# A change to a kernel

A Trainium2 kernel in Tile for eight cores. Each change is traced through the code before it is run; then its result is given, and at the end why.

## The inputs

From the reference program:

~~~python
D_MODEL = 1024
BATCH = 1
SEQ = 2048
DEPTH = 2
GRID_W = 64
CTX_LEN = 256
N_MIXERS = 2
N_A = (DEPTH + 1) // 2
N_B = DEPTH // 2
N_HEADS = 8
NOPE_DIM = 128
ROPE_DIM = 64
V_DIM = 128
Q_LORA = 384
KV_LORA = 256
ATTN_W = N_HEADS * V_DIM
MLA_IN = Q_LORA + KV_LORA + ROPE_DIM + ATTN_W
ROPE_BASE = 10000.0
Q_BLOCK = 128
CONV_W = D_MODEL
CONV_K = 31
CONV_PAD = CONV_K // 2
EPS = 1e-6
kernel_name = "hybrid_mla_conformer_prefix_dit"
_drawn_inputs = setup_float32
def setup_float32(seed: int = 0) -> dict:
    key = jax.random.key(0)
    ks = iter(jax.random.split(key, 32))
    f32 = jnp.float32
    def nrm(shape, scale):
        return jax.random.normal(next(ks), shape, f32) * scale
    d = D_MODEL
    return {
        "x": nrm((BATCH, SEQ, d), 1.0),
        "c": nrm((BATCH, d), 1.0),
        "ctx": nrm((BATCH, CTX_LEN, d), 1.0),
        "c_ctx": nrm((d,), 1.0),
        "w_mod": nrm((DEPTH, d, 3 * d), 0.3 * d ** -0.5),
        "b_mod": nrm((DEPTH, 3 * d), 0.01),
        "g_pre": 1.0 + nrm((DEPTH, d), 0.02),
        "g_post": 1.0 + nrm((DEPTH, d), 0.02),
        "mla_w_in": nrm((N_A, d, MLA_IN), d ** -0.5),
        "mla_g_q": 1.0 + nrm((N_A, Q_LORA), 0.02),
        "mla_w_uq": nrm((N_A, Q_LORA, N_HEADS * (NOPE_DIM + ROPE_DIM)), Q_LORA ** -0.5),
        "mla_g_kv": 1.0 + nrm((N_A, KV_LORA), 0.02),
        "mla_w_ukv": nrm((N_A, KV_LORA, N_HEADS * (NOPE_DIM + V_DIM)), KV_LORA ** -0.5),
        "mla_w_o": nrm((N_A, ATTN_W, d), ATTN_W ** -0.5),
        "cv_w_in": nrm((N_B, d, 3 * CONV_W), d ** -0.5),
        "cv_w_dw": nrm((N_B, CONV_K, 1, CONV_W), CONV_K ** -0.5),
        "cv_b_dw": nrm((N_B, CONV_W), 0.01),
        "cv_g_ln": 1.0 + nrm((N_B, CONV_W), 0.02),
        "cv_b_ln": nrm((N_B, CONV_W), 0.01),
        "cv_w_o": nrm((N_B, CONV_W, d), CONV_W ** -0.5),
    }
def setup_float32(seed=0):
    import zlib
    import numpy as np
    out = dict(_drawn_inputs(seed))
    spreads = {}
    factors = {'ctx': 5.01,
     'c_ctx': 3.106,
     'b_mod': 3.262,
     'g_pre': 8.0,
     'g_post': 8.0,
     'mla_g_q': 8.0,
     'mla_g_kv': 8.0,
     'cv_b_dw': 46.778,
     'cv_g_ln': 35.909,
     'cv_b_ln': 64.0}
    for name, (base, spread) in spreads.items():
        noise = np.random.default_rng([zlib.crc32(name.encode()), seed]).standard_normal(out[name].shape)
        drawn = base * np.exp(spread * noise) if base else spread * noise
        out[name] = __import__('jax').numpy.asarray(drawn.astype(out[name].dtype))
    for name, factor in factors.items():
        out[name] = (out[name] * factor).astype(out[name].dtype)
    return out
def setup_inputs():
    return {k: jnp.asarray(v).astype(jnp.bfloat16) for k, v in setup_float32(0).items()}
~~~

## The kernel

This version passes the check below. Parts that the changes do not touch are left out, as marked.

~~~python
import math
import numpy as np
import concourse.bass as bass
from concourse import mybir
from concourse.libnrt import PhysicalAddress
from concourse.replica_groups import get_dma_mask_from_physical, logical_to_physical_core_id
ACT = mybir.ActivationFunctionType
ALU = mybir.AluOpType
AX = mybir.AxisListType
BF = mybir.dt.bfloat16
F16 = mybir.dt.float16
F32 = mybir.dt.float32
CORES = ("core_a", "core_b", "hbm")
GROUPS = [list(range(8))]
EPS = 1e-6
NT = 320
def input_shard_spec():
    return {
        "ctx": (None, CORES, None),
        "w_mod": (None, None, CORES),
        "b_mod": (None, CORES),
        "mla_w_uq": (None, None, CORES),
        "mla_w_ukv": (None, None, CORES),
    }
def phys_of(logical, node):
    return PhysicalAddress.from_phys(logical_to_physical_core_id(logical, node), node_id=node)
def _rope_tables():
    half = 32
    freqs = (1.0 / (10000.0 ** (np.arange(0, half, 2, dtype=np.float32) / half))).astype(np.float32)
    t = np.arange(2048)
    rows = (t // 64).astype(np.float32)
    cols = (t % 64).astype(np.float32)
    ar = rows[None, :] * freqs[:, None]
    ac = cols[None, :] * freqs[:, None]
    cos = np.concatenate([np.cos(ar), np.cos(ar), np.cos(ac), np.cos(ac)], 0)
    sin = np.concatenate([-np.sin(ar), np.sin(ar), -np.sin(ac), np.sin(ac)], 0)
    return np.concatenate([cos, sin], 0).astype(np.float16)
def kernel(tc, ins, outs):
# ... lines 39 to 56 left out
    u_dram = nc.dram_tensor("u_scratch", [1024, 288], F16, kind="Internal")
    wd_dram = nc.dram_tensor("wd_scratch", [1024, 32], BF, kind="Internal")
    pool_cm = tc.sbuf_pool(name="sb", bufs=1)
    psum_cm = tc.psum_pool(name="ps", bufs=1)
    with pool_cm as sb, psum_cm as ps:
        cur = [0]
        def alloc(shape, dt, name, at=None):
            n = mybir.dt.size(dt)
            for s in shape[1:]:
                n *= s
            n = (n + 31) // 32 * 32
            if at is None:
                off = cur[0]
                cur[0] += n
            else:
                off = at[0]
                at[0] += n
            return sb.tile(shape, dt, name=name, offset=off)
        banks = [ps.tile([128, 512], F32, name=f"bank{i}") for i in range(8)]
        ident = alloc([128, 128], F16, "ident")
        identb = alloc([128, 128], BF, "identb")
        ones = alloc([128, 128], BF, "ones")
        emat = alloc([128, 128], F16, "emat")
        i32m = alloc([128, 32], F16, "i32m")
        maskt = alloc([128, 32], F16, "maskt")
        eps = alloc([128, 1], F32, "eps")
        vecs = alloc([128, 56], F32, "vecs")
        mall0 = alloc([128, 8, 6], F32, "mall0")
# ... lines 85 to 88 left out
        gp1 = alloc([1, 1024], BF, "gp1")
        gg1bc = alloc([128, 1024], F16, "gg1bc")
        xT = alloc([128, 8, NT], BF, "xT")
        sg = alloc([128, 8, 288], F16, "sg")
        wo = alloc([128, 8, 1024], BF, "wo")
        cwo = alloc([128, 8, 1024], BF, "cwo")
        r_x = [cur[0] - 16384]
        xin2 = alloc([128, 3, 1024], BF, "xin2", r_x)
        wc = alloc([128, 256, 32], F16, "wc")
        osend = alloc([128, 8, 288], F16, "osend")
        ot = alloc([128, 8, 288], F16, "ot")
        small = alloc([128, 64], F32, "small")
        sxx = alloc([128, 288], F32, "sxx")
        r1 = [cur[0]]
        win = alloc([128, 8, 704], BF, "win", r1)
        wm0 = alloc([128, 8, 384], BF, "wm0", r1)
        wm1 = alloc([128, 8, 384], BF, "wm1", r1)
        wkr = alloc([128, 8, 128], BF, "wkr", r1)
        r1b = [cur[0]]
        cwin = alloc([128, 8, 2048], BF, "cwin", r1b)
        r1g = [max(r1[0], r1b[0])]
        r1h = [r1g[0]]
        wing = alloc([128, 8, 1024], BF, "wing", r1g)
        cwing = alloc([128, 8, 1024], BF, "cwing", r1h)
        r1_end = r1g[0]
        r2_start = r1_end
        r2 = [r2_start]
        kvall = alloc([128, 3, 8, 288], F16, "kvall", r2)
        cqall = alloc([128, 3, 8, 256], F16, "cqall", r2)
# ... lines 118 to 141 left out
        on = [alloc([128, 128], F16, f"on{i}", r2b) for i in range(2)]
        mx = [alloc([128, 8], F32, f"mx{i}", r2b) for i in range(4)]
        r2a = [max(r2f[0], r2b[0])]
        uq = alloc([128, 3, 256], BF, "uq", r2a)
        ukv = alloc([128, 2, 256], BF, "ukv", r2a)
# ... lines 147 to 150 left out
        tq = alloc([128, 2048], F16, "tq", r2a)
        r2c = [r2_start]
        og = alloc([128, 8, 288], F16, "og", r2c)
        yg = alloc([128, 8, 288], F16, "yg", r2c)
        ysq = alloc([128, 4, 288], BF, "ysq", r2c)
        yg2 = alloc([128, 4, 288], BF, "yg2", r2c)
        xy = alloc([128, 4, 288], BF, "xy", r2c)
        x1 = alloc([128, 8, 288], F16, "x1", r2c)
        h1 = alloc([128, 8, 288], F16, "h1", r2c)
        rsy = alloc([128, 288], F16, "rsy", r2c)
        rs1 = alloc([128, 288], F16, "rs1", r2c)
        lny = alloc([128, 288], F32, "lny", r2c)
        s1t = alloc([128, 288], F32, "s1t", r2c)
        x1tok = alloc([128, 2, 1024], F16, "x1tok", r2c)
        usb = alloc([128, 8, 288], F16, "usb", r2c)
        usig = alloc([128, 2, 288], F16, "usig", r2c)
        ush = alloc([128, 3, 4, 264], F16, "ush", r2c)
        gs = alloc([128, 8, 256], F16, "gs", r2c)
        cT = alloc([128, 8, 256], F16, "cT", r2c)
        csq = alloc([128, 8, 256], BF, "csq", r2c)
        mu = alloc([128, 256], F32, "mu", r2c)
        mu16 = alloc([128, 256], F16, "mu16", r2c)
        var = alloc([128, 256], F32, "var", r2c)
        rl = alloc([128, 256], F16, "rl", r2c)
        z = alloc([128, 8, 256], F16, "z", r2c)
        dg = alloc([128, 8, 128], BF, "dg", r2c)
        yf = alloc([128, 2, 1024], F16, "yf", r2c)
        outsb = alloc([128, 2, 1024], BF, "outsb", r2c)
        r2d = [r1[0] * 0 + cur[0]]
        every = [alloc([128, 8, 1024], BF, f"every{t}", r2d) for t in range(2)]
        E_ = mybir.EngineType
        order_cm = tc.manual_schedule(engines={E_.PE, E_.DVE, E_.Activation, E_.SP, E_.Pool})
        with order_cm:
            pid = nc.sync.partition_id()
            xd = ins["x"][0]
            nc.scalar.preload_act_table_set("silu_and_others")
            nc.sync.dma_start(out=xin[:, 0, :], in_=xd[bass.ds(pid * 256, 128), :])
            nc.sync.dma_start(out=xin[:, 1, :], in_=xd[bass.ds(pid * 256 + 128, 128), :])
            nc.scalar.dma_start(out=cvec[:, 0, :], in_=ins["c"][0].rearrange("(p k) -> p k", p=128))
            nc.scalar.dma_start(out=cvec[:, 1, :], in_=ins["c_ctx"].rearrange("(p k) -> p k", p=128))
            nc.scalar.dma_start(out=xin[32:64, 2, :], in_=ins["ctx"][0])
            nc.sync.dma_start(out=xin[0:16, 2, :], in_=xd[bass.ds((pid * 256 + 2032) % 2048, 16), :])
            nc.sync.dma_start(out=xin[16:32, 2, :], in_=xd[bass.ds((pid * 256 + 256) % 2048, 16), :])
            nc.sync.dma_start(out=wm0[:], in_=ins["w_mod"][0].rearrange("(p k) n -> p k n", p=128))
            nc.scalar.dma_start(out=ident[:], in_=eye_d[:, :])
            nc.gpsimd.dma_start(out=vrow[0:8, :], in_=ins["g_pre"][0].rearrange("(k n) -> k n", n=128))
            nc.gpsimd.dma_start(out=bmt[:], in_=ins["b_mod"][:, :].unsqueeze(0))
            for i, ap in enumerate([ins["g_pre"][1], ins["g_post"][0], ins["cv_b_dw"][0], ins["cv_g_ln"][0], ins["cv_b_ln"][0]]):
                nc.gpsimd.dma_start(out=vrow[8 * i + 8:8 * i + 16, :], in_=ap.rearrange("(k n) -> k n", n=128))
            nc.gpsimd.dma_start(out=vrow[48:51, :], in_=ins["mla_g_q"][0].rearrange("(k n) -> k n", n=128))
            nc.gpsimd.dma_start(out=vrow[51:53, :], in_=ins["mla_g_kv"][0].rearrange("(k n) -> k n", n=128))
            nc.vector.memset(ones[:], 1.0)
            nc.vector.memset(eps[:], EPS)
            nc.vector.memset(small[:, 0:3], 1024.0)
            nc.vector.memset(v[:, :, 128:129], 1.0)
            nc.vector.memset(wdT[:], 0.0)
            nc.vector.memset(osend[:, 0, 0:16], 0.0)
            nc.vector.memset(osend[:, 7, 16:32], 0.0)
            w = ins["mla_w_in"][0].rearrange("(k p) n -> p k n", p=128)
            nc.sync.dma_start(out=win[:, 0:4, :], in_=w[:, 0:4, 0:704])
            nc.sync.dma_start(out=tk[:], in_=tk_d[bass.ds(pid, 1), :, :].rearrange("o p n -> p (o n)"))
            nc.sync.dma_start(out=emat[:], in_=e_d[:, :])
            nc.scalar.activation(csil[:].rearrange("p k s -> p s k"), cvec[:], ACT.Silu)
            nc.scalar.preload_act_table_set("natural_log_exp_and_others")
            mps = banks[7]
            def modulation(l, wm, ns):
                for i in range(3):
                    o = mps[:, i * 2:i * 2 + ns]
                    for k in range(8):
                        nc.tensor.matmul(o, lhsT=wm[:, k, 128 * i:128 * i + 128], rhs=csil[:, k, 0:ns], start=k == 0, stop=False)
                    nc.tensor.matmul(o, lhsT=bmt[0:1, l, 128 * i:128 * i + 128], rhs=ones[0:1, 0:ns], start=False, stop=True)
            def gather(dst, src, pattern):
                with tc.collective(replica_groups=GROUPS, shared_outs=[dst], sems=1) as cc:
                    (recv,) = cc.sems
                    inc = cc.remote_dma_broadcast_einops(dst, src, remote_sem=recv, repeat=pattern)
                    cc.wait_inc(recv, inc, acquire=[dst])
            def rstd(out, src, tmp, n):
                nc.scalar.activation(tmp, src, ACT.Ln, bias=eps[0:tmp.shape[0], :], scale=1.0 / n)
                nc.scalar.activation(out, tmp, ACT.Exp, scale=-0.5)
            nc.scalar.activation(xn[:, 0, :].bitcast(BF), xin[:, 0, :], ACT.Square, accum_out=small[:, 0:1])
            nc.vector.tensor_copy(identb[:], ident[:])
            nc.vector.tensor_tensor_reduce(xn[:, 1, :].bitcast(BF), xin[:, 1, :], xin[:, 1, :], 1.0, 0.0, ALU.mult, ALU.add, small[:, 1:2])
            nc.scalar.activation(xn[0:64, 2, :].bitcast(BF), xin[0:64, 2, :], ACT.Square, accum_out=small[0:64, 2:3])
            rstd(small[:, 8:11], small[:, 0:3], small[:, 4:7], 1024)
            modulation(0, wm0, 2)
            nc.vector.tensor_copy(msend0[:], mps[:, 0:6])
            for t in range(3):
                np_ = 128 if t < 2 else 64
                nc.vector.tensor_scalar(xn[0:np_, t, :], xin[0:np_, t, :], small[0:np_, 8 + t:9 + t], None, op0=ALU.mult)
            gather(mall0[:], msend0[:], "R p f -> S p R f")
            nc.gpsimd.memset(win[0:1, 4, 0:1], 0.0)
# ... lines 242 to 269 left out
            def rotate(eng, wt, s0, d0):
                src = wt[:, :, s0:s0 + 64].rearrange("p k (a b i) -> p k a b i", a=2, b=2)
                dst = wt[:, :, d0:d0 + 64].rearrange("p k (a b i) -> p k a b i", a=2, b=2)
                return src, dst
# ... lines 274 to 306 left out
            def gate_mm(m):
                gp = banks[4 + m % 4][:, 0:288]
                for k in range(8):
                    nc.tensor.matmul(gp, lhsT=wing[:, k, 128 * m:128 * m + 128], rhs=h[:, k, 0:288], start=k == 0, stop=k == 7)
                return gp
            def gate_act(m):
                nc.scalar.activation(sg[:, m, :], banks[4 + m % 4][:, 0:288], ACT.Silu)
# ... lines 314 to 338 left out
            SC = 1.0 / math.sqrt(192.0)
# ... lines 340 to 355 left out
            def queries(i, bks):
                c0 = 512 * i
                for c in range(3):
                    nc.tensor.matmul(bks[0][:], lhsT=uq[:, c, 0:128], rhs=cq_f[:, c, c0:c0 + 512], start=c == 0, stop=c == 2)
                nc.scalar.activation(qn[:, c0:c0 + 512], bks[0][:], ACT.Copy, scale=SC)
                for c in range(3):
                    nc.tensor.matmul(bks[1][:], lhsT=uq[:, c, 128:256], rhs=cq_f[:, c, c0:c0 + 512], start=c == 0, stop=c == 2)
                nc.vector.tensor_tensor(qr[:, c0:c0 + 512], bks[1][:], tq[:, c0:c0 + 512], op=ALU.mult)
# ... lines 364 to 370 left out
            def chunk(i, j, use):
                c0, n = kchunks[j]
                bk = banks[ring[0] % 7]
                ring[0] += 1
                use.append(bk)
                qs = slice(128 * i, 128 * i + 128)
                nc.tensor.matmul(bk[:, 0:n], lhsT=qn[:, qs], rhs=kn[:, c0:c0 + n], start=True, stop=False)
                nc.tensor.matmul(bk[:, 0:n], lhsT=qr[:, qs], rhs=kr[:, c0:c0 + n], start=False, stop=True)
                nc.vector.reduce_max(mx[i % 4][:, j:j + 1], bk[:, 0:n], axis=AX.X)
            def values(i, c_lo, c_hi):
                pt = ptr[i % 3]
                for c in range(c_lo, c_hi):
                    nc.tensor.matmul(obank[:, 0:129], lhsT=pt[:, c, :], rhs=v[:, c, :], start=c == 0, stop=c == 17)
                if c_hi == 18:
                    m = mx[i % 4]
                    m = mx[i % 4]
                    nc.vector.reciprocal(m[:, 6:7], obank[:, 128:129])
                    nc.vector.tensor_scalar(on[i % 2][:], obank[:, 0:128], m[:, 6:7], None, op0=ALU.mult)
            def turn(t, otp=otp):
                nc.tensor.transpose(otp, on[t % 2][:], ident[:])
                r, o = t // 2, 32 + 128 * (t % 2)
                nc.vector.tensor_copy(osend[:, r, o:o + 128], otp)
                if t % 2 == 1 and r < 7:
                    nc.gpsimd.tensor_copy(osend[:, r + 1, 0:16], osend[:, r, 272:288])
                if t % 2 == 0 and r > 0:
                    nc.gpsimd.tensor_copy(osend[:, r - 1, 16:32], osend[:, r, 32:48])
# ... lines 397 to 412 left out
            def softmax(i, use):
                p = pt_[i % 2]
                for (c0, n), bk in zip(kchunks, use):
                    nc.scalar.activation(p[:, c0:c0 + n], bk[:, 0:n], ACT.Exp, bias=mx[i % 4][:, 5:6])
                if i < 15:
                    nc.sync.dma_start_transpose(out=ptr[i % 3][:], in_=p[:])
                    nc.sync.dma_start(out=cwin[:, i // 2, 1024 * (i % 2):1024 * (i % 2) + 1024], in_=cw[:, i // 2, 1024 * (i % 2):1024 * (i % 2) + 1024])
                    if i % 2 == 1:
                        nc.sync.dma_start(out=wo[:, i // 2, :], in_=wow[:, i // 2, :])
            def ring_pair():
                ring[0] += 2
                return [banks[(ring[0] - 2) % 7], banks[(ring[0] - 1) % 7]]
# ... lines 425 to 450 left out
            nc.sync.dma_start(out=wo[:, 7, :], in_=wow[:, 7, :])
            nc.sync.dma_start(out=xin2[:, 0:2, :], in_=xd[bass.ds(pid * 256, 256), :].rearrange("(t p) n -> p t n", p=128))
            nc.sync.dma_start(out=xin2[0:16, 2, :], in_=xd[bass.ds((pid * 256 + 2032) % 2048, 16), :])
            nc.sync.dma_start(out=xin2[16:32, 2, :], in_=xd[bass.ds((pid * 256 + 256) % 2048, 16), :])
            def flip(j):
                c0, n = kchunks[j]
                bk = banks[ring[0] % 7][:].bitcast(F16)
                ring[0] += 1
                for c in range(n // 128):
                    nc.tensor.transpose(bk[:, 128 * c:128 * c + 128], pt_[1][:, c0 + 128 * c:c0 + 128 * c + 128], ident[:])
                nc.vector.tensor_copy(ptr[15 % 3][:, c0 // 128:(c0 + n) // 128, :], bk[:, 0:n].rearrange("p (c q) -> p c q", q=128))
            def gate_late(m):
                gp = banks[ring[0] % 7][:, 0:288]
                ring[0] += 1
                for k in range(8):
                    nc.tensor.matmul(gp, lhsT=wing[:, k, 128 * m:128 * m + 128], rhs=h[:, k, 0:288], start=k == 0, stop=k == 7)
                nc.scalar.activation(sg[:, m, :], gp, ACT.Silu)
            def values_late(t, bk):
                for c in range(18):
                    nc.tensor.matmul(bk[:, 0:129], lhsT=ptr[t % 3][:, c, :], rhs=v[:, c, :], start=c == 0, stop=c == 17)
                m = mx[t % 4]
                nc.vector.reciprocal(m[:, 6:7], bk[:, 128:129])
                nc.vector.tensor_scalar(on[t % 2][:], bk[:, 0:128], m[:, 6:7], None, op0=ALU.mult)
            gate_late(4)
            values(13, 0, 18)
            flip(0)
            flip(1)
            turn(13)
            gate_late(5)
            flip(2)
            flip(3)
            flip(4)
            late = ring_pair()
            values_late(15, late[0])
            values_late(14, late[1])
            turn(15)
            turn(14, late[0][:].bitcast(F16)[:, 512:640])
            gate_late(6)
            gate_late(7)
            nc.scalar.preload_act_table_set("natural_log_exp_and_others")
            for t in range(3):
                np_ = 128 if t < 2 else 32
                xb = banks[t][:].bitcast(BF)
                for k in range(8):
                    nc.tensor.transpose(xb[:, k * np_:(k + 1) * np_], xin2[0:np_, t, 128 * k:128 * k + 128], identb[0:np_, 0:np_])
                pv = xb[:, 0:8 * np_].rearrange("p (k n) -> p k n", k=8)
                if t < 2:
                    nc.vector.tensor_copy(xT[:, :, 32 + 128 * t:160 + 128 * t], pv)
                else:
                    nc.vector.tensor_copy(xT[:, :, 0:32], pv)
            with tc.collective(replica_groups=GROUPS, shared_outs=[ot[:], mall1[:]], sems=2) as cc:
                ra, rb = cc.sems
                ia = cc.remote_dma_broadcast_einops(ot[:], osend[:], remote_sem=ra, rearrange="R p S f -> S p R f")
                ib = cc.remote_dma_broadcast_einops(mall1[:], msend1[:], remote_sem=rb, repeat="R p f -> S p R f")
                cc.wait_inc(ra, ia, acquire=[ot[:]])
                cc.wait_inc(rb, ib, acquire=[mall1[:]])
            nc.gpsimd.memset(cwing[0:1, 0, 0:1], 0.0)
            nc.gpsimd.memset(cwo[0:1, 0, 0:1], 0.0)
            nc.sync.dma_start(out=cwing[:], in_=cw[:, :, 2048:3072])
            nc.sync.dma_start(out=cwo[:], in_=ins["cv_w_o"][0].rearrange("(k p) n -> p k n", p=128))
            for k in range(8):
                nc.vector.tensor_tensor(og[:, k, :], ot[:, k, :], sg[:, k, :], op=ALU.mult)
            sy, sxy, syy = (banks[i][:, 0:288] for i in (5, 6, 7))
            sq8 = pt_[0][:].bitcast(BF).rearrange("p (k n) -> p k n", k=8)
            def y_mm(ms, k):
                for m in ms:
                    nc.tensor.matmul(banks[m % 4][:, 0:288], lhsT=wo[:, k, 128 * m:128 * m + 128], rhs=og[:, k, :], start=k == 0, stop=k == 7)
            def y_out(m):
                yp = banks[m % 4][:, 0:288]
                nc.scalar.activation(ysq[:, m % 4, :], yp, ACT.Square)
                nc.vector.tensor_scalar(yg[:, m, :], yp, gg0[:, m:m + 1], None, op0=ALU.mult)
                nc.scalar.activation(yg2[:, m % 4, :], yg[:, m, :], ACT.Square)
                nc.vector.tensor_tensor(xy[:, m % 4, :], yg[:, m, :], xT[:, m, 0:288], op=ALU.mult)
            def y_sum(m):
                for o, t in ((sy, ysq), (sxy, xy), (syy, yg2)):
                    nc.tensor.matmul(o, lhsT=ones[:], rhs=t[:, m % 4, :], start=m == 0, stop=m == 7)
# ... lines 527 to 554 left out
            def yr_step(k):
                nc.vector.tensor_tensor(yg[:, k:k + 2, :], yg[:, k:k + 2, :], rsy[:].unsqueeze(1).to_broadcast([128, 2, 288]), op=ALU.mult)
            def x1_step(k):
                nc.vector.tensor_tensor(x1[:, k:k + 2, :], yg[:, k:k + 2, :], xT[:, k:k + 2, 0:288], op=ALU.add)
            def og_step(k):
                nc.vector.tensor_tensor(og[:, k, :], x1[:, k, :], rs1[:], op=ALU.mult)
            nc.vector.tensor_tensor(s1t[:], syy, rsy[:], op=ALU.mult)
            yr_step(0)
            nc.vector.scalar_tensor_tensor(s1t[:], sxy, 2.0, s1t[:], op0=ALU.mult, op1=ALU.add)
            nc.vector.tensor_tensor(s1t[:], s1t[:], rsy[:], op=ALU.mult)
            nc.vector.tensor_tensor(s1t[:], s1t[:], sxx[:], op=ALU.add)
            nc.vector.tensor_scalar(s1t[:], s1t[:], 0.0, None, op0=ALU.max)
            x1_step(0)
            yr_step(2)
# ... lines 569 to 571 left out
            x1_step(4)
            rstd(rs1[:], s1t[:], lny[:], 1024)
            nc.scalar.preload_act_table_set("silu_and_others")
            og_step(0)
            og_step(1)
            x1_step(6)
            for k in range(8):
                if k < 3:
                    nc.vector.tensor_scalar(h1[:, k, :], og[:, k, :], a1[:, k:k + 1], m1c[:, k:k + 1], op0=ALU.mult, op1=ALU.add)
                else:
                    nc.scalar.activation(h1[:, k, :], og[:, k, :], ACT.Identity, bias=m1c[:, k:k + 1], scale=a1[:, k:k + 1])
                if k < 6:
                    og_step(k + 2)
            def ba_mm(m, k):
                nc.tensor.matmul(banks[2 * (m % 2)][:, 0:288], lhsT=cwin[:, k, 1024 + 128 * m:1152 + 128 * m], rhs=h1[:, k, :], start=k == 0, stop=k == 7)
                nc.tensor.matmul(banks[2 * (m % 2) + 1][:, 0:288], lhsT=cwin[:, k, 128 * m:128 * m + 128], rhs=h1[:, k, :], start=k == 0, stop=k == 7)
            def ba_out(m):
                b1 = banks[2 * (m % 2)][:, 0:288]
                b0 = banks[2 * (m % 2) + 1][:, 0:288]
                th = usig[:, m % 2, :]
                nc.scalar.activation(th, b1, ACT.Tanh, scale=0.5)
                nc.vector.scalar_tensor_tensor(usb[:, m, 16:272], th[:, 32:288], 1.0, b0[:, 32:288], op0=ALU.add, op1=ALU.mult)
                nc.vector.scalar_tensor_tensor(usb[:, m, 0:16], th[:, 0:16], 1.0, b0[:, 0:16], op0=ALU.add, op1=ALU.mult)
                nc.vector.scalar_tensor_tensor(usb[:, m, 272:288], th[:, 16:32], 1.0, b0[:, 16:32], op0=ALU.add, op1=ALU.mult)
                ends = usb[:, m, :].rearrange("p (a b) -> p a b", b=16)[:, 0:18:17, :]
                nc.vector.tensor_tensor(ends, ends, maskt[:].rearrange("p (a b) -> p a b", b=16), op=ALU.mult)
                dr = u_dram[128 * m:128 * m + 128, :]
                nc.sync.dma_start(out=dr, in_=usb[:, m, :])
                for s in range(4):
                    nc.sync.dma_start(out=ush[32 * s:32 * s + 32, m % 3, :, 0:263], in_=dr.rearrange("(g c) n -> c g n", c=32)[:, :, 8 * s + 1:8 * s + 264])
            def conv(m):
                cp = banks[4][:, 0:256]
                for j in range(8):
                    for g in range(4):
                        nc.tensor.matmul(cp[32 * g:32 * g + 32, :], lhsT=wc[:, (m * 4 + g) * 8 + j, :], rhs=ush[:, m % 3, g, j:j + 256], start=j == 0, stop=j == 7, tile_position=(0, 32 * g))
                nc.scalar.activation(cT[:, m, :], cp, ACT.Identity, bias=B_DW[:, m:m + 1])
                nc.scalar.activation(csq[:, m, :], cp, ACT.Square, bias=B_DW[:, m:m + 1])
            def ln_sum(m):
                nc.tensor.matmul(banks[6][:, 0:256], lhsT=ones[:], rhs=cT[:, m, :], start=m == 0, stop=m == 7)
                nc.tensor.matmul(banks[7][:, 0:256], lhsT=ones[:], rhs=csq[:, m, :], start=m == 0, stop=m == 7)
            def g_mm(m):
                b2 = banks[m % 4][:, 0:256]
                for k in range(8):
                    nc.tensor.matmul(b2, lhsT=cwing[:, k, 128 * m:128 * m + 128], rhs=h1[:, k, 32:288], start=k == 0, stop=k == 7)
            def g_out(m):
                nc.scalar.activation(gs[:, m, :], banks[m % 4][:, 0:256], ACT.Silu)
            for k in range(8):
                ba_mm(0, k)
                ba_mm(1, k)
            ba_out(0)
            ba_out(1)
            for k in range(8):
                nc.tensor.matmul(banks[6 + k // 4][:, 128 * (k % 4):128 * (k % 4) + 128], lhsT=ones[:], rhs=dg[:, k, :], start=True, stop=True)
            for i in range(2):
                nc.tensor.matmul(banks[4 + i][:], lhsT=ones[0:1, :], rhs=gp1[0:1, 512 * i:512 * i + 512], start=True, stop=True)
                nc.scalar.copy(gg1bc[:, 512 * i:512 * i + 512], banks[6 + i][:])
            for i in range(2):
                nc.vector.tensor_tensor(gg1bc[:, 512 * i:512 * i + 512], banks[4 + i][:], gg1bc[:, 512 * i:512 * i + 512], op=ALU.mult)
            for t in range(2):
                tp = banks[5][:].bitcast(F16)
                for k in range(8):
                    nc.tensor.transpose(tp[:, 128 * k:128 * k + 128], x1[:, k, 32 + 128 * t:160 + 128 * t], ident[:])
                nc.vector.tensor_copy(x1tok[:, t, :], tp)
            for m in range(2, 8):
                for k in range(8):
                    ba_mm(m, k)
                ba_out(m)
                conv(m - 2)
                if m >= 3:
                    ln_sum(m - 3)
            g_mm(0)
            g_mm(1)
            g_out(0)
            g_out(1)
            ln_sum(5)
            conv(6)
            g_mm(2)
            g_mm(3)
            g_out(2)
            g_out(3)
            ln_sum(6)
            nc.scalar.preload_act_table_set("natural_log_exp_and_others")
            conv(7)
            g_mm(4)
            ln_sum(7)
            for m in range(5, 8):
                g_mm(m)
            nc.vector.tensor_scalar(mu[:], banks[6][:, 0:256], 1.0 / 1024, None, op0=ALU.mult)
            nc.vector.tensor_tensor(var[:], mu[:], mu[:], op=ALU.mult)
            nc.vector.scalar_tensor_tensor(var[:], banks[7][:, 0:256], 1.0 / 1024, var[:], op0=ALU.mult, op1=ALU.subtract)
            nc.vector.tensor_scalar(var[:], var[:], 0.0, None, op0=ALU.max)
            nc.scalar.activation(var[:], var[:], ACT.Ln, bias=eps[:])
            nc.scalar.activation(rl[:], var[:], ACT.Exp, scale=-0.5)
            nc.vector.tensor_copy(mu16[:], mu[:])
            for m in range(8):
                nc.vector.tensor_tensor(cT[:, m, :], cT[:, m, :], mu16[:], op=ALU.subtract)
            for m in range(4, 8):
                g_out(m)
            for m in range(8):
                nc.vector.tensor_tensor(cT[:, m, :], cT[:, m, :], rl[:], op=ALU.mult)
                nc.scalar.activation(z[:, m, :], cT[:, m, :], ACT.Silu, bias=B_LN[:, m:m + 1], scale=G_LN[:, m:m + 1])
                if m >= 1:
                    nc.vector.tensor_tensor(z[:, m - 1, :], z[:, m - 1, :], gs[:, m - 1, :], op=ALU.mult)
            nc.vector.tensor_tensor(z[:, 7, :], z[:, 7, :], gs[:, 7, :], op=ALU.mult)
            nc.scalar.preload_act_table_set("natural_log_exp_and_others")
            for t in range(2):
                for k in range(8):
                    for i in range(2):
                        nc.tensor.matmul(banks[4 + 2 * t + i][:], lhsT=z[:, k, 128 * t:128 * t + 128], rhs=cwo[:, k, 512 * i:512 * i + 512], start=k == 0, stop=k == 7)
            P2P = mybir.EngineType.Pool
            with tc.collective(replica_groups=GROUPS, shared_outs=[every[0][:], every[1][:]], sems=2) as cc:
                for t in range(2):
                    st = small[:, 16 + 8 * t:24 + 8 * t]
                    for i in range(2):
                        nc.scalar.activation(yf[:, t, 512 * i:512 * i + 512].bitcast(BF), banks[4 + 2 * t + i][:], ACT.Square, accum_out=st[:, i:i + 1])
                    nc.vector.tensor_tensor(st[:, 2:3], st[:, 0:1], st[:, 1:2], op=ALU.add)
                    rstd(st[:, 3:4], st[:, 2:3], st[:, 4:5], 1024)
                    for i in range(2):
                        sl = slice(512 * i, 512 * i + 512)
                        nc.vector.scalar_tensor_tensor(yf[:, t, sl], banks[4 + 2 * t + i][:], st[:, 3:4], gg1bc[:, sl], op0=ALU.mult, op1=ALU.mult)
                        nc.vector.tensor_tensor(outsb[:, t, sl], yf[:, t, sl], x1tok[:, t, sl], op=ALU.add)
                    for arm in tc.SwitchCoreId([P2P], n=128):
                        rank = arm.logical % 8
                        root = phys_of(arm.logical - rank, arm.node_id_4)
                        cc.remote_dma(
                            every[t][:, rank, :],
                            outsb[:, t, :],
                            remote_sem=cc.sems[t],
                            pid=root.pnc,
                            routing_id=root.rid,
                            dma_engine_mask=get_dma_mask_from_physical(arm.pa.phys, root.phys),
                        )
                        if rank == 0:
                            total = 0
                            for r in range(8):
                                total += bin(get_dma_mask_from_physical(phys_of(arm.logical + r, arm.node_id_4).phys, root.phys)).count("1")
                            cc.wait_inc(cc.sems[t], total, acquire=[every[t][:]])
                    with tc.If(pid == 0):
                        nc.sync.dma_start(out=outs[0][0].rearrange("(r t p) f -> p r t f", p=128, t=2)[:, :, t, :], in_=every[t][:])
~~~

## The check

Each version is built for the chip and then run in the instruction-level simulator with its race detector on. The run must end, and the outputs must be finite and agree with the reference within bounds. A version can fail by a data race, a semaphore race, a deadlock, NaN or inf, wrong values, a read of memory that it has not written, or a refusal by the build. The simulator fills memory that was never written with NaN and refuses most reads of bytes that still belong to an earlier tile. Tile gives a tile its slot at its first write; tiles of one tag take their slots in the order in which the code first writes them, while other ready work may be reordered; a deadlock over slots is found when the kernel is built.

## Change 1, to the kernel above

~~~diff
--- before.py
+++ after.py
@@ -99,6 +99,7 @@
         ot = alloc([128, 8, 288], F16, "ot")
         small = alloc([128, 64], F32, "small")
         sxx = alloc([128, 288], F32, "sxx")
+        mhalf = alloc([128, 1], F32, "mhalf")
         r1 = [cur[0]]
         win = alloc([128, 8, 704], BF, "win", r1)
         wm0 = alloc([128, 8, 384], BF, "wm0", r1)
@@ -164,20 +165,21 @@
         x1tok = alloc([128, 2, 1024], F16, "x1tok", r2c)
         usb = alloc([128, 8, 288], F16, "usb", r2c)
         usig = alloc([128, 2, 288], F16, "usig", r2c)
-        ush = alloc([128, 3, 4, 264], F16, "ush", r2c)
-        gs = alloc([128, 8, 256], F16, "gs", r2c)
-        cT = alloc([128, 8, 256], F16, "cT", r2c)
-        csq = alloc([128, 8, 256], BF, "csq", r2c)
-        mu = alloc([128, 256], F32, "mu", r2c)
-        mu16 = alloc([128, 256], F16, "mu16", r2c)
-        var = alloc([128, 256], F32, "var", r2c)
-        rl = alloc([128, 256], F16, "rl", r2c)
-        z = alloc([128, 8, 256], F16, "z", r2c)
+        ush = alloc([128, 8, 4, 264], F16, "ush", r2c)
+        gs = [alloc([128, 8, 128], F16, f"gs{b}", r2c) for b in range(2)]
+        cT = [alloc([128, 8, 128], F16, f"cT{b}", r2c) for b in range(2)]
+        csq = [alloc([128, 8, 128], BF, f"csq{b}", r2c) for b in range(2)]
+        mu16 = [alloc([128, 128], F16, f"mu{b}", r2c) for b in range(2)]
+        rl = [alloc([128, 128], F16, f"rl{b}", r2c) for b in range(2)]
+        lst = [alloc([128, 8], F32, f"lst{b}", r2c) for b in range(2)]
+        dgl = [alloc([128, 2, 128], F16, f"dgl{b}", r2c) for b in range(2)]
+        z = [alloc([128, 8, 128], F16, f"z{b}", r2c) for b in range(2)]
         dg = alloc([128, 8, 128], BF, "dg", r2c)
-        yf = alloc([128, 2, 1024], F16, "yf", r2c)
-        outsb = alloc([128, 2, 1024], BF, "outsb", r2c)
-        r2d = [r1[0] * 0 + cur[0]]
-        every = [alloc([128, 8, 1024], BF, f"every{t}", r2d) for t in range(2)]
+        yf = alloc([128, 2, 1024], F32, "yf", [r2_start])
+        pieces = [(0, 0, 512), (0, 512, 512)] + [(1, 256 * i, 256) for i in range(4)]
+        outsb = [alloc([128, n], BF, f"outsb{q}", r2c) for q, (t, c0, n) in enumerate(pieces)]
+        r2d = [cur[0]]
+        every = [alloc([128, 8, n], BF, f"every{q}", r2d) for q, (t, c0, n) in enumerate(pieces)]
         E_ = mybir.EngineType
         order_cm = tc.manual_schedule(engines={E_.PE, E_.DVE, E_.Activation, E_.SP, E_.Pool})
         with order_cm:
@@ -201,6 +203,7 @@
             nc.gpsimd.dma_start(out=vrow[51:53, :], in_=ins["mla_g_kv"][0].rearrange("(k n) -> k n", n=128))
             nc.vector.memset(ones[:], 1.0)
             nc.vector.memset(eps[:], EPS)
+            nc.gpsimd.memset(mhalf[:], -0.5)
             nc.vector.memset(small[:, 0:3], 1024.0)
             nc.vector.memset(v[:, :, 128:129], 1.0)
             nc.vector.memset(wdT[:], 0.0)
@@ -476,7 +479,6 @@
             flip(0)
             flip(1)
             turn(13)
-            gate_late(5)
             flip(2)
             flip(3)
             flip(4)
@@ -485,6 +487,7 @@
             values_late(14, late[1])
             turn(15)
             turn(14, late[0][:].bitcast(F16)[:, 512:640])
+            gate_late(5)
             gate_late(6)
             gate_late(7)
             nc.scalar.preload_act_table_set("natural_log_exp_and_others")
@@ -596,25 +599,52 @@
                 ends = usb[:, m, :].rearrange("p (a b) -> p a b", b=16)[:, 0:18:17, :]
                 nc.vector.tensor_tensor(ends, ends, maskt[:].rearrange("p (a b) -> p a b", b=16), op=ALU.mult)
                 dr = u_dram[128 * m:128 * m + 128, :]
-                nc.sync.dma_start(out=dr, in_=usb[:, m, :])
+                nc.gpsimd.dma_start(out=dr, in_=usb[:, m, :])
                 for s in range(4):
-                    nc.sync.dma_start(out=ush[32 * s:32 * s + 32, m % 3, :, 0:263], in_=dr.rearrange("(g c) n -> c g n", c=32)[:, :, 8 * s + 1:8 * s + 264])
-            def conv(m):
-                cp = banks[4][:, 0:256]
+                    nc.sync.dma_start(out=ush[32 * s:32 * s + 32, m, :, 0:263], in_=dr.rearrange("(g c) n -> c g n", c=32)[:, :, 8 * s + 1:8 * s + 264])
+            cring = [0]
+            def conv(m, b):
+                cp = banks[4 + cring[0] % 2][:, 0:128]
+                cring[0] += 1
                 for j in range(8):
                     for g in range(4):
-                        nc.tensor.matmul(cp[32 * g:32 * g + 32, :], lhsT=wc[:, (m * 4 + g) * 8 + j, :], rhs=ush[:, m % 3, g, j:j + 256], start=j == 0, stop=j == 7, tile_position=(0, 32 * g))
-                nc.scalar.activation(cT[:, m, :], cp, ACT.Identity, bias=B_DW[:, m:m + 1])
-                nc.scalar.activation(csq[:, m, :], cp, ACT.Square, bias=B_DW[:, m:m + 1])
-            def ln_sum(m):
-                nc.tensor.matmul(banks[6][:, 0:256], lhsT=ones[:], rhs=cT[:, m, :], start=m == 0, stop=m == 7)
-                nc.tensor.matmul(banks[7][:, 0:256], lhsT=ones[:], rhs=csq[:, m, :], start=m == 0, stop=m == 7)
-            def g_mm(m):
-                b2 = banks[m % 4][:, 0:256]
-                for k in range(8):
-                    nc.tensor.matmul(b2, lhsT=cwing[:, k, 128 * m:128 * m + 128], rhs=h1[:, k, 32:288], start=k == 0, stop=k == 7)
-            def g_out(m):
-                nc.scalar.activation(gs[:, m, :], banks[m % 4][:, 0:256], ACT.Silu)
+                        nc.tensor.matmul(cp[32 * g:32 * g + 32, :], lhsT=wc[:, (m * 4 + g) * 8 + j, :], rhs=ush[:, m, g, j + 128 * b:j + 128 * b + 128], start=j == 0, stop=j == 7, tile_position=(0, 32 * g))
+                nc.scalar.activation(cT[b][:, m, :], cp, ACT.Identity, bias=B_DW[:, m:m + 1])
+            def conv_sq(m, b):
+                nc.vector.tensor_tensor(csq[b][:, m, :], cT[b][:, m, :], cT[b][:, m, :], op=ALU.mult)
+            def ln_sum(m, b):
+                nc.tensor.matmul(banks[6 + b][:, 0:1], lhsT=cT[b][:, m, :], rhs=ones[:, 0:1], start=m == 0, stop=False)
+                nc.tensor.matmul(banks[6 + b][:, 1:2], lhsT=csq[b][:, m, :], rhs=ones[:, 0:1], start=False, stop=m == 7)
+            def g_mm(ms, b, bank):
+                for m in ms:
+                    for k in range(8):
+                        nc.tensor.matmul(bank[:, 128 * (m % 4):128 * (m % 4) + 128], lhsT=cwing[:, k, 128 * m:128 * m + 128], rhs=h1[:, k, 32 + 128 * b:160 + 128 * b], start=k == 0, stop=k == 7)
+            def g_out(q, b, bank):
+                nc.scalar.activation(gs[b][:, 4 * q:4 * q + 4, :], bank[:].rearrange("p (m n) -> p m n", m=4), ACT.Silu)
+            def ln_stats(b):
+                st = lst[b]
+                nc.vector.tensor_scalar(st[:, 0:2], banks[6 + b][:, 0:2], 1.0 / 1024, None, op0=ALU.mult)
+                nc.vector.tensor_scalar(dgl[b][:, 0, :], ident[:], st[:, 0:1], None, op0=ALU.mult)
+                nc.vector.scalar_tensor_tensor(st[:, 2:3], st[:, 0:1], st[:, 0:1], st[:, 1:2], op0=ALU.mult, op1=ALU.subtract)
+                nc.vector.tensor_scalar(st[:, 3:4], st[:, 2:3], -1.0, 0.0, op0=ALU.mult, op1=ALU.max)
+                nc.vector.tensor_scalar(st[:, 5:6], st[:, 3:4], EPS, None, op0=ALU.add)
+                nc.gpsimd.tensor_tensor(st[:, 4:5], st[:, 5:6], mhalf[:], op=ALU.pow)
+            def ln_spread(b, i):
+                if i == 1:
+                    nc.vector.tensor_scalar(dgl[b][:, 1, :], ident[:], lst[b][:, 4:5], None, op0=ALU.mult)
+                o = banks[6 + b][:, 128 + 128 * i:256 + 128 * i]
+                nc.tensor.matmul(o, lhsT=ones[:], rhs=dgl[b][:, i, :], start=True, stop=True)
+                nc.scalar.copy((mu16, rl)[i][b][:], o)
+            def ln_center(b):
+                for q in range(2):
+                    nc.vector.tensor_tensor(cT[b][:, 4 * q:4 * q + 4, :], cT[b][:, 4 * q:4 * q + 4, :], mu16[b][:].unsqueeze(1).to_broadcast([128, 4, 128]), op=ALU.subtract)
+            def ln_scale(m, b):
+                nc.vector.tensor_tensor(cT[b][:, m, :], cT[b][:, m, :], rl[b][:], op=ALU.mult)
+                nc.scalar.activation(z[b][:, m, :], cT[b][:, m, :], ACT.Silu, bias=B_LN[:, m:m + 1], scale=G_LN[:, m:m + 1])
+            def z_gate(m, b):
+                nc.vector.tensor_tensor(z[b][:, m, :], z[b][:, m, :], gs[b][:, m, :], op=ALU.mult)
+            def out_mm(b, k, i):
+                nc.tensor.matmul(banks[2 * b + i][:], lhsT=z[b][:, k, :], rhs=cwo[:, k, 512 * i:512 * i + 512], start=k == 0, stop=k == 7)
             for k in range(8):
                 ba_mm(0, k)
                 ba_mm(1, k)
@@ -627,8 +657,8 @@
                 nc.scalar.copy(gg1bc[:, 512 * i:512 * i + 512], banks[6 + i][:])
             for i in range(2):
                 nc.vector.tensor_tensor(gg1bc[:, 512 * i:512 * i + 512], banks[4 + i][:], gg1bc[:, 512 * i:512 * i + 512], op=ALU.mult)
-            for t in range(2):
-                tp = banks[5][:].bitcast(F16)
+            def rows(t):
+                tp = banks[7][:].bitcast(F16)
                 for k in range(8):
                     nc.tensor.transpose(tp[:, 128 * k:128 * k + 128], x1[:, k, 32 + 128 * t:160 + 128 * t], ident[:])
                 nc.vector.tensor_copy(x1tok[:, t, :], tp)
@@ -636,75 +666,126 @@
                 for k in range(8):
                     ba_mm(m, k)
                 ba_out(m)
-                conv(m - 2)
+                if m < 4:
+                    rows(m - 2)
                 if m >= 3:
-                    ln_sum(m - 3)
-            g_mm(0)
-            g_mm(1)
-            g_out(0)
-            g_out(1)
-            ln_sum(5)
-            conv(6)
-            g_mm(2)
-            g_mm(3)
-            g_out(2)
-            g_out(3)
-            ln_sum(6)
-            nc.scalar.preload_act_table_set("natural_log_exp_and_others")
-            conv(7)
-            g_mm(4)
-            ln_sum(7)
-            for m in range(5, 8):
-                g_mm(m)
-            nc.vector.tensor_scalar(mu[:], banks[6][:, 0:256], 1.0 / 1024, None, op0=ALU.mult)
-            nc.vector.tensor_tensor(var[:], mu[:], mu[:], op=ALU.mult)
-            nc.vector.scalar_tensor_tensor(var[:], banks[7][:, 0:256], 1.0 / 1024, var[:], op0=ALU.mult, op1=ALU.subtract)
-            nc.vector.tensor_scalar(var[:], var[:], 0.0, None, op0=ALU.max)
-            nc.scalar.activation(var[:], var[:], ACT.Ln, bias=eps[:])
-            nc.scalar.activation(rl[:], var[:], ACT.Exp, scale=-0.5)
-            nc.vector.tensor_copy(mu16[:], mu[:])
-            for m in range(8):
-                nc.vector.tensor_tensor(cT[:, m, :], cT[:, m, :], mu16[:], op=ALU.subtract)
-            for m in range(4, 8):
-                g_out(m)
-            for m in range(8):
-                nc.vector.tensor_tensor(cT[:, m, :], cT[:, m, :], rl[:], op=ALU.mult)
-                nc.scalar.activation(z[:, m, :], cT[:, m, :], ACT.Silu, bias=B_LN[:, m:m + 1], scale=G_LN[:, m:m + 1])
-                if m >= 1:
-                    nc.vector.tensor_tensor(z[:, m - 1, :], z[:, m - 1, :], gs[:, m - 1, :], op=ALU.mult)
-            nc.vector.tensor_tensor(z[:, 7, :], z[:, 7, :], gs[:, 7, :], op=ALU.mult)
-            nc.scalar.preload_act_table_set("natural_log_exp_and_others")
-            for t in range(2):
-                for k in range(8):
+                    conv(m - 3, 0)
+                if m >= 4:
+                    conv_sq(m - 4, 0)
+            g_mm(range(0, 4), 0, banks[0])
+            g_out(0, 0, banks[0])
+            conv(5, 0)
+            conv_sq(4, 0)
+            g_mm(range(4, 8), 0, banks[1])
+            g_out(1, 0, banks[1])
+            conv(6, 0)
+            conv_sq(5, 0)
+            for m in range(5):
+                ln_sum(m, 0)
+            conv(7, 0)
+            conv_sq(6, 0)
+            conv_sq(7, 0)
+            ln_sum(5, 0)
+            conv(0, 1)
+            ln_sum(6, 0)
+            ln_sum(7, 0)
+            ln_stats(0)
+            conv(1, 1)
+            ln_spread(0, 0)
+            ln_center(0)
+            conv(2, 1)
+            ln_spread(0, 1)
+            ln_scale(0, 0)
+            ln_scale(1, 0)
+            z_gate(0, 0)
+            conv(3, 1)
+            for m in range(2, 8):
+                ln_scale(m, 0)
+                z_gate(m - 1, 0)
+            z_gate(7, 0)
+            P2P = mybir.EngineType.Pool
+            outr = outs[0][0].rearrange("(r t p) f -> p r t f", p=128, t=2)
+            with tc.collective(replica_groups=GROUPS, shared_outs=[e[:] for e in every], sems=len(pieces)) as cc:
+                def finish(b):
+                    st = small[:, 16 + 8 * b:24 + 8 * b]
                     for i in range(2):
-                        nc.tensor.matmul(banks[4 + 2 * t + i][:], lhsT=z[:, k, 128 * t:128 * t + 128], rhs=cwo[:, k, 512 * i:512 * i + 512], start=k == 0, stop=k == 7)
-            P2P = mybir.EngineType.Pool
-            with tc.collective(replica_groups=GROUPS, shared_outs=[every[0][:], every[1][:]], sems=2) as cc:
-                for t in range(2):
-                    st = small[:, 16 + 8 * t:24 + 8 * t]
-                    for i in range(2):
-                        nc.scalar.activation(yf[:, t, 512 * i:512 * i + 512].bitcast(BF), banks[4 + 2 * t + i][:], ACT.Square, accum_out=st[:, i:i + 1])
-                    nc.vector.tensor_tensor(st[:, 2:3], st[:, 0:1], st[:, 1:2], op=ALU.add)
-                    rstd(st[:, 3:4], st[:, 2:3], st[:, 4:5], 1024)
+                        junk = outsb[b][:] if b == 0 and i == 0 else ysq[:].rearrange("p a n -> p (a n)")[:, 0:512]
+                        nc.scalar.activation(junk, banks[2 * b + i][:], ACT.Square, scale=1.0 / 32, accum_out=st[:, i:i + 1])
                     for i in range(2):
                         sl = slice(512 * i, 512 * i + 512)
-                        nc.vector.scalar_tensor_tensor(yf[:, t, sl], banks[4 + 2 * t + i][:], st[:, 3:4], gg1bc[:, sl], op0=ALU.mult, op1=ALU.mult)
-                        nc.vector.tensor_tensor(outsb[:, t, sl], yf[:, t, sl], x1tok[:, t, sl], op=ALU.add)
-                    for arm in tc.SwitchCoreId([P2P], n=128):
-                        rank = arm.logical % 8
-                        root = phys_of(arm.logical - rank, arm.node_id_4)
-                        cc.remote_dma(
-                            every[t][:, rank, :],
-                            outsb[:, t, :],
-                            remote_sem=cc.sems[t],
-                            pid=root.pnc,
-                            routing_id=root.rid,
-                            dma_engine_mask=get_dma_mask_from_physical(arm.pa.phys, root.phys),
-                        )
-                        if rank == 0:
-                            total = 0
-                            for r in range(8):
-                                total += bin(get_dma_mask_from_physical(phys_of(arm.logical + r, arm.node_id_4).phys, root.phys)).count("1")
-                            cc.wait_inc(cc.sems[t], total, acquire=[every[t][:]])
-                    with tc.If(pid == 0):
-                        nc.sync.dma_start(out=outs[0][0].rearrange("(r t p) f -> p r t f", p=128, t=2)[:, :, t, :], in_=every[t][:])
+                        nc.vector.tensor_tensor(yf[:, b, sl], banks[2 * b + i][:], gg1bc[:, sl], op=ALU.mult)
+                    nc.vector.scalar_tensor_tensor(st[:, 2:3], st[:, 0:1], st[:, 1:2], eps[:], op0=ALU.add, op1=ALU.add)
+                    nc.gpsimd.tensor_tensor(st[:, 3:4], st[:, 2:3], mhalf[:], op=ALU.pow)
+                    for q, (t, c0, n) in enumerate(pieces):
+                        if t == b:
+                            nc.vector.scalar_tensor_tensor(outsb[q][:], yf[:, t, c0:c0 + n], st[:, 3:4], x1tok[:, t, c0:c0 + n], op0=ALU.mult, op1=ALU.add)
+                def send(b):
+                    for q, (t, c0, n) in enumerate(pieces):
+                        if t == b:
+                            for arm in tc.SwitchCoreId([P2P], n=128):
+                                rank = arm.logical % 8
+                                root = phys_of(arm.logical - rank, arm.node_id_4)
+                                cc.remote_dma(
+                                    every[q][:, rank, :],
+                                    outsb[q][:],
+                                    remote_sem=cc.sems[q],
+                                    pid=root.pnc,
+                                    routing_id=root.rid,
+                                    dma_engine_mask=get_dma_mask_from_physical(arm.pa.phys, root.phys),
+                                )
+                def receive(b):
+                    for q, (t, c0, n) in enumerate(pieces):
+                        if t == b:
+                            for arm in tc.SwitchCoreId([P2P], n=128):
+                                rank = arm.logical % 8
+                                root = phys_of(arm.logical - rank, arm.node_id_4)
+                                if rank == 0:
+                                    total = 0
+                                    for r in range(8):
+                                        total += bin(get_dma_mask_from_physical(phys_of(arm.logical + r, arm.node_id_4).phys, root.phys)).count("1")
+                                    cc.wait_inc(cc.sems[q], total, acquire=[every[q][:]])
+                            with tc.If(pid == 0):
+                                nc.sync.dma_start(out=outr[:, :, t, c0:c0 + n], in_=every[q][:])
+                for k in range(8):
+                    for i in range(2):
+                        out_mm(0, k, i)
+                conv(4, 1)
+                for m in range(4):
+                    conv_sq(m, 1)
+                finish(0)
+                send(0)
+                for m in range(3):
+                    ln_sum(m, 1)
+                conv(5, 1)
+                conv(6, 1)
+                conv_sq(4, 1)
+                for m in range(3, 5):
+                    ln_sum(m, 1)
+                conv(7, 1)
+                for m in range(5, 8):
+                    conv_sq(m, 1)
+                g_mm(range(0, 2), 1, banks[0])
+                for m in range(5, 8):
+                    ln_sum(m, 1)
+                ln_stats(1)
+                g_mm(range(2, 4), 1, banks[0])
+                ln_spread(1, 0)
+                ln_center(1)
+                g_out(0, 1, banks[0])
+                g_mm(range(4, 8), 1, banks[1])
+                ln_spread(1, 1)
+                ln_scale(0, 1)
+                ln_scale(1, 1)
+                z_gate(0, 1)
+                g_out(1, 1, banks[1])
+                for m in range(2, 8):
+                    ln_scale(m, 1)
+                    z_gate(m - 1, 1)
+                z_gate(7, 1)
+                receive(0)
+                for k in range(8):
+                    for i in range(2):
+                        out_mm(1, k, i)
+                finish(1)
+                send(1)
+                receive(1)
~~~

### Trace

1. The diff, in order.
- `mhalf`: new [128,1] F32, 32 bytes, ahead of `r1`; everything placed from `cur[0]` moves by 32 bytes.
- `ush` goes from 3 to 8 slots. `gs`, `cT`, `csq`, `z`, `mu16`, `rl` split into two token halves; `lst` and `dgl` are new; `mu` and `var` go. `yf` becomes F32 at `r2_start`; `outsb` and `every` become six pieces.
- `nc.gpsimd.memset(mhalf[:], -0.5)` is added.
- `gate_late(5)` moves after `turn(14, ...)`; the ring order of banks changes.
- The `dr` store moves from sync to gpsimd; the convolution alternates banks 4 and 5.
- Layer-norm sums go to columns 0 and 1 of bank 6 or 7, and spreading is by diagonal matmul; rstd is a gpsimd `pow`.
- `rows` uses bank 7 instead of 5.
- The output collective opens earlier, with six semaphores and separate `send` and `receive`.

2. Space. The new `r2c` chain is 32896 bytes through `x1tok`, then `usb` 4608, `usig` 1152, `ush` 16896, `gs`, `cT`, `csq` 12288, statistics 2112, `z` 4096, `dg` 2048, `outsb` 4096: 80192. The old chain had `ush` 6336, statistics 3072 and `yf` 4096, so growth is 5504. The printed fixed part is 75232, and regions one add 32768 + 16384, giving 204576 plus lines 85 to 88 for the end of the new `r2c` chain. The usable space is about 208 KiB, so about 8,300 bytes remain above the end of the `r2c` chain, less the four unseen lines. The exact total cannot be formed, but nothing printed overflows.

3. Does `yf` destroy live bytes? It spans `r2_start` + 0 to 8192, over `og` (0 to 4608) and most of `yg` (4608 to 9216). The last reads are `h1` from `og` and `x1_step` from `yg`, both before `ba_mm`. `ysq` begins at 9216, so junk through `ysq[...][:, 0:512]` is separate; it has 1152 elements. `x1` begins at 16128 and `h1` at 20736, and `g_mm` for b=1 still reads `h1` safely.

4. Does `every` hit `cwing`, still read after the collective opens? Pieces 0 and 1 are 8·512·2 = 8192 bytes each, pieces 2 to 5 are 4096 each: 32768, exactly the span of `cwin`. `cwing` starts at +32768. The last `cwin` read is `ba_mm(7, 7)`, written before the collective, whose `shared_outs` name these tiles. No overlap with a live tile.

5. `mhalf` and `pow`. The bytes are written once by Pool before use, under that name. Operands `st[:, 5:6]`, `mhalf[:]`, `st[:, 2:3]` are SBUF fp32 with all partitions, so the PSUM ban on GpSimd is met. The Trainium skill does not say whether `pow` is offered there; no printed line rules it out. Values are var + EPS above zero, so no NaN follows.

6. `gate_late(5)`. With gate 4 at ring r, flips 0 to 4 take r+1 to r+5, `late` takes r+6 and r+7 (mod 7: r), gates 5 to 7 take r+1, r+2, r+3. `late[1]` reuses gate 4's bank after its Silu; gates reuse flip banks after their copies. Tile orders same-bank pairs. `wing` and `h` were already read at that late point by gates 6 and 7.

7. The store on gpsimd. `nc.gpsimd.dma_start(out=dr, in_=usb[:, m, :])` then sync loads of `dr`. Could the load pass the store? A store and a later load of the same rows are not ordered by a shared queue either, so the earlier form needed a semaphore wait too; the dependency on the `u_dram` rows is what Tile tracks, across engines. Both sides are F16. Rows are distinct for each m, and `ush[:, m]` is never reused.

8. Convolution reads. For b=0, j=0 the columns are 0 to 127; for b=1, j=7 they are 135 to 262. The load fills 0:263, so column 263 is never touched. The four g outputs lie in separate quadrants; the Trainium skill's PSUM page clears written bits per bank and quadrant, so the four j chains do not disturb one another. Banks 4 and 5 were last used for `gp1`, read by the `gg1bc` multiply.

9. Order of the halves. For b=0: the loop gives conv 0 to 4 and squares 0 to 3; then conv 5, square 4, conv 6, square 5, sums 0 to 4, conv 7, squares 6 and 7, sums 5, 6, 7. For b=1: conv 0 to 3, 4, squares 0 to 3, sums 0 to 2, conv 5 and 6, square 4, sums 3 and 4, conv 7, squares 5 to 7, sums 5 to 7. Every sum follows its square, and every square its conv.

10. Do the two sums in one bank clear each other? At m=0 column 0 has `start` true: bits of the bank clear, column 0 is written. Column 1 has `start=False` with its bit clear, so it overwrites. At m=4 both bits are set and both add; m=7 likewise. No other start lands in bank 6 or 7 during the chain: `rows(0)`, `rows(1)` run at m=2, 3, before bank 7's first sum, and `ln_spread` comes after `ln_stats`. Column 0 never gets `stop=True`. By the same page `last_mm` behaves as 0x0, and column 1's last matmul carries it for the bank.

11. Arithmetic. Sums over channels leave tokens on partitions: `st[:, 0:2]` holds mean and mean square. `mu*mu - E` times -1, max 0, is the variance. `ones` against diag gives out[i, n] = mu[n] on all partitions, likewise rstd. `ln_spread` starts clear bits, but earlier data is already copied out or still readable, and same-bank accesses are serialized. The mixed BF and F16 operand pair also stood in the old `ln_sum`; here only the sides swap.

12. Gate banks. `g_mm(range(0, 4), 0, banks[0])` runs four sequential groups at columns 0, 128, 256, 384; a later start clears bits, not finished data. For b=1, bank 0 is rewritten only after `finish(0)` reads it. `out_mm(1)` uses banks 2 and 3, last read by `ba_out(7)`.

13. `finish`. Square with scale 1/32 sums to the mean square over 1024; both halves plus `eps`, then `pow`. `outsb` is `yf * rstd + x1tok`, as before algebraically. `outsb[0]` as junk is rewritten by its true value before `send(0)`. ScalarE now needs Tanh, Silu, Square, Identity and Copy only, after the `silu_and_others` preload that already served Tanh.

14. Semaphores and blocking. Each piece q has its own `cc.sems[q]`, and `total` sums the same eight masks. Could Pool block itself? Each core issues `send(0)` before `receive(0)`; root's wait needs only those sends. Root then does `finish(1)` and `send(1)` before `receive(1)`. Other ranks' arms hold no `cc.wait_inc`. No cycle, and no two waits share increments. Output pieces cover columns 0:512, 512:1024 and four of 256, disjoint.

15. Weighing. Nothing followed to a failure. The riskiest new access is column 1's first matmul with `start=False` in a bank shared with column 0; `start=m == 0` on column 0 just before it closes that. Residual risk is `pow` on gpsimd, the unseen bytes of lines 85 to 88, and the builder's view of the unstopped column. The forecast is a pass.

Verdict before the run: it passes the check (chance of passing: 77 in 100).

### Result

The version passed the check.

## Why change 1 passed

A near version read memory that it had not written, or went out of bounds:

~~~text
concourse.bass_interp.WorkerFailure: Worker process crashed during simulation: 1 (exit code 1), 2 (exit code 1), 3 (exit code 1), 4 (exit code 1), 5 (exit code 1), 6 (exit code 1), 7 (exit code 1), 8 (exit code 1)
Worker 1 raised RuntimeError: Attempt to read data for sbuf tensor csq1_201 (id: 96) accessed memory that's potentially conflicting with
- qr_177 (line 74, id: 72)
(The other workers' errors are in this exception's `raised`, and on stderr.)
~~~

From that version to this one:

~~~diff
--- before.py
+++ after.py
@@ -759,8 +759,9 @@
                 conv(5, 1)
                 conv(6, 1)
+                conv_sq(4, 1)
                 for m in range(3, 5):
                     ln_sum(m, 1)
                 conv(7, 1)
-                for m in range(4, 8):
+                for m in range(5, 8):
                     conv_sq(m, 1)
                 g_mm(range(0, 2), 1, banks[0])
~~~

The weakest place is the order of squares and sums in the second token half. `ln_sum(m, 1)` reads both `cT[1][:, m, :]` and `csq[1][:, m, :]`. In the earlier kernel `conv(m)` wrote `csq` itself, so any sum placed after its convolution was safe. The change moves the square into a separate `conv_sq(m, b)`, and `manual_schedule` keeps the written order on the engines.

Here `conv_sq(m, 1)` runs for m = 0 to 3, then for 4 after `conv(6, 1)`, and only then come `ln_sum(3, 1)` and `ln_sum(4, 1)`. Squares 5 to 7 precede sums 5 to 7.

The near version lacks the line `conv_sq(4, 1)` there and starts its later loop at 4, so sum 4 reads slice 4 of `csq[1]` before any write. The message says that a read of `csq1_201` meets bytes potentially conflicting with `qr_177`, an earlier tile. It does not name the instruction, but only `ln_sum` reads `csq[1]`, and `ln_sum(4, 1)` is the only such read that the near version puts ahead of its square.

The deciding rule comes from the check and the message: most reads of bytes that still belong to an earlier tile are refused, the one in `ln_sum` among them.

The trace in hindsight. Step 9 decided it: it listed every square and sum of both halves, and for half 1 "square 4, sums 3 and 4" is exactly the order that the near version breaks. The recounted totals hold: 80192, 5504 and 75232 bytes. Step 14 asks whether Pool blocks itself at `cc.wait_inc`; as called here it executes nothing, so that question does not arise.

The pass settles, for builder and simulator, the doubts over `pow` on gpsimd, the unseen bytes of the left-out allocations, and column 0 never receiving `stop=True`. None of this was run on a chip.

To carry over. When a producer is split out of the routine that used to write a buffer, and the loops are then interleaved by hand, list for each index the producer's and the consumer's place in the written order, including the odd index at the edge of a loop range.
